# A change to a kernel

A Trainium2 kernel in raw Bass. Each change is traced through the code before it is run; then its result is given, and at the end why.

## The inputs

From the reference program:

~~~python
D_MODEL = 1024
BATCH = 1
SEQ = 128
DEPTH = 2
DEC_BATCH = 1
DEC_SEQ = 1024
PAST_LEN = 128
GRID_W = 64
EPS = 1e-6
D_A = 512
SHORT_K = 3
EMB_DIM = 33
FILT_ORDER = 64
DECAY_TARGET = 1e-2
FAST_DECAY_PCT = 0.3
SLOW_DECAY_PCT = 1.5
MIN_DECAY = math.log(DECAY_TARGET) / SLOW_DECAY_PCT
MAX_DECAY = math.log(DECAY_TARGET) / FAST_DECAY_PCT
N_HEADS_B = 8
Q_RANK = 256
KV_RANK = 256
NOPE_DIM = 64
ROPE_DIM = 32
V_DIM = 64
ROPE_BASE = 10000.0
D_B = N_HEADS_B * V_DIM
QK_DIM = NOPE_DIM + ROPE_DIM
ATTN_SCALE = 1.0 / math.sqrt(QK_DIM)
Q_BLOCK = 128
D_C = 1024
N_GROUPS_C = 8
G_C = D_C // N_GROUPS_C
N_EVEN = (DEPTH + 1) // 2
N_ODD = DEPTH // 2
IN_E = 4 * D_A + Q_RANK + KV_RANK + ROPE_DIM + D_B
SPLIT_E = [3 * D_A, 4 * D_A, 4 * D_A + Q_RANK, 4 * D_A + Q_RANK + KV_RANK, 4 * D_A + Q_RANK + KV_RANK + ROPE_DIM]
kernel_name = 'hybrid_hyena_mla_fnet_prefix_step'
~~~

The reference program's inputs, by name, type and shape:

~~~text
x_prompt: float32 [1, 128, 1024]
x_sample: float32 [1, 1024, 1024]
c: float32 [1, 1024]
cache_ckv: float32 [1, 1, 128, 256]
cache_krope: float32 [1, 1, 128, 32]
c_ctx: float32 [1024]
norm_g: float32 [2, 1024]
w_mod: float32 [2, 1024, 3072]
b_mod: float32 [2, 3072]
w_in_e: float32 [1, 1024, 3104]
conv_w: float32 [1, 3, 1536]
conv_b: float32 [1, 1536]
filt_w1: float32 [1, 33, 64]
filt_b1: float32 [1, 64]
filt_w2: float32 [1, 64, 64]
filt_b2: float32 [1, 64]
filt_w3: float32 [1, 64, 1024]
hyena_skip: float32 [1, 512]
q_norm_g: float32 [1, 256]
kv_norm_g: float32 [1, 256]
w_uq: float32 [1, 256, 768]
w_ukv: float32 [1, 256, 1024]
w_out_e: float32 [1, 1024, 1024]
w_in_o: float32 [1, 1024, 2048]
fnet_w: float32 [1, 8, 128, 128]
w_out_o: float32 [1, 1024, 1024]
final_g: float32 [1024]
~~~

## The kernel

This version passes the check below. Parts that the changes do not touch are left out, as marked.

~~~python
import math
from contextlib import ExitStack
import numpy as np
import concourse.bass as bass
from concourse import mybir
F32 = mybir.dt.float32
F32R = mybir.dt.float32r
ALU = mybir.AluOpType
ACT = mybir.ActivationFunctionType
P = 128
D = 1024
KT = D // P
LS, LP = 1024, 128
TOK = LS + LP
NT = TOK // P
PROMPT = NT - 1
# ... lines 17 to 20 left out
CA = DA // P
# ... lines 22 to 24 left out
HEADS, NOPE, ROPE, VD, RANK = 8, 64, 32, 64, 256
QK = NOPE + ROPE
SCALE = 1.0 / math.sqrt(QK)
PAST = 128
KEYS = PAST + LS
ALLKEYS = KEYS + LP
KS3 = KEYS // 3
# ... lines 32 to 38 left out
STEP_BANK = [{"q0": 3, "q1": 6, "q2": 7, "k0": 1, "k1": 0, "k2": 2, "k3": 3}, {"q0": 3, "q1": 4, "q2": 5, "k0": 1, "k1": 0, "k2": 2, "k3": 3}]
OUT_BANK = [5, 2, 5, 2, 5, 2, 5, 5, 4]
R_BMOD, R_NG, R_CW, R_CB, R_SKIP, R_ALL = 0, 48, 64, 100, 112, 116
# ... lines 42 to 45 left out
def build(nc, T):
    ctx = ExitStack()
    with ctx:
        place = [0]
        def sb(name, width, also_rounded=False):
            base = (nc.sbuf_base + 63) // 64 * 64 + 4 * place[0]
            place[0] += (width + 7) // 8 * 8
            plain = nc.alloc_sbuf_tensor_at(name, [P, width], F32, offset=base)
            return (plain, nc.alloc_sbuf_tensor_at(name + "_r", [P, width], F32R, offset=base)) if also_rounded else plain
        def sem(name):
            return ctx.enter_context(nc.semaphore(name))
        def sems(name, n):
            return [sem(f"{name}{i}") for i in range(n)]
        def split(ap, a):
            return ap.rearrange("p (a b) -> p a b", a=a)
        H, H_r = sb("H", 18432, True)
        H2 = 9216
        SCR, SCR_r = sb("SCR", 9600, True)
        WR, WR_r = sb("WR", 5120, True)
        KV, KV_r = sb("KV", 12544, True)
        WX, WX_r = sb("WX", 1024, True)
        KR_, VR = KV[:, 0:7424], KV[:, 7424:12544]
        bank = ctx.enter_context(nc.psum_tensor("bank", [P, 8, 512], F32))
# ... lines 69 to 82 left out
        rope_q = sb("rope_q", LS)
        kro = split(sb("kro", 10 * ROPE)[:, :], 10)
        krs = split(sb("krs", 8 * ROPE)[:, :], 8)
        krr = split(sb("krr", 10 * ROPE)[:, :], 10)
        fw1 = sb("fw1", FO)
        fw2 = sb("fw2", FO)
        fb = sb("fb", 2)
        fw3 = sb("fw3", 2 * DA)
        tp = split(sb("tp", 2 * P)[:, :], 2)
        tpi = split(sb("tpi", 2 * P)[:, :], 2)
        ssq = sb("ssq", 3 * NT)
        rstd = sb("rstd", 3 * NT)
        ssq2 = sb("ssq2", 2 * NT)
        rstd2 = sb("rstd2", 2 * NT)
# ... lines 97 to 104 stand in the diff
        mod_rows2 = LATS[0:2, 0:6 * P]
        hT = [split(H_r[:, a:a + KT * TOK], KT) for a in (0, H2)]
        h_tmp = [KR_[:, 512 * i:512 * (i + 1)] for i in range(4)]
        w_lat_raw = split(VR[:, 0:KT * LAT], KT)
        w_lat = [split(WR_r[:, 768:5120], KT), split(KV_r[:, 7424:7424 + KT * LAT], KT)]
        sd = H[:, 0:NT * 2 * DA].rearrange("p (t s n) -> p t s n", t=NT, s=2)
        zz = H[:, H2:H2 + NK * 4 * DA].rearrange("p (k q n) -> p k q n", k=NK, q=4)
        yT = split(H[:, 0:KT * TOK], KT)
        y1T = split(SCR[:, 0:KT * TOK], KT)
        wo_raw = [split(H[:, a:a + KT * D], KT) for a in (H2, 0)]
        wo_hi = [[KV_r[:, D * k:D * (k + 1)] for k in range(KT)], [H_r[:, D * k:D * (k + 1)] for k in range(KT, 2 * KT)]]
        wo_lo = [[SCR_r[:, 4096 + D * k:4096 + D * (k + 1)] for k in range(5)] + [WX_r[:, :], WR_r[:, 0:D], WR_r[:, D:2 * D]],
                 [H_r[:, D * k:D * (k + 1)] for k in range(KT)]]
        y_in = [yT, y1T]
# ... lines 119 to 122 left out
        u1 = SCR[:, 0:TOK]
        vt = SCR[:, TOK:2 * TOK]
        x0 = SCR[:, 2 * TOK:3 * TOK]
        ga = SCR[:, 3 * TOK:4 * TOK]
        gb = SCR[:, 4 * TOK:5 * TOK]
        f_z = KR_[:, 4864:4864 + TOK]
        f_x = KR_[:, 6144:6144 + TOK]
        f_r = KR_[:, 0:TOK]
        f_h = [split(SCR[:, 1024 * i:1024 * (i + 1)], 2) for i in range(2)]
        f_mag = [split(SCR[:, 2048 + 1024 * i:3072 + 1024 * i], 2) for i in range(2)]
        norm_rows = WX[0:1, 0:2 * DA]
        ks = split(SCR[:, 0:2048], 4)
        vs = split(SCR[:, 2048:4096], 4)
        kp = split(SCR[:, 4096:6144], 4)
        vp = split(SCR[:, 6144:8192], 4)
# ... lines 138 to 147 stand in the diff
        o_raw = [split(WR[:, 1024 * i:1024 * (i + 1)], KT) for i in (0, 2)]
        o_lo = [split(WR_r[:, 1024 * i:1024 * (i + 1)], KT) for i in (0, 2)]
        o_hi = [split(WR_r[:, 1024 * i:1024 * (i + 1)], KT) for i in (1, 3)]
        decay = [WR[:, 2048 + DA * t:2048 + DA * (t + 1)] for t in range(6)] + [VR[:, 4608:5120], SCR[:, 8832:8832 + DA], WX[:, 0:DA]]
        tf = [WR[:, 2048 * i:2048 * (i + 1)].rearrange("p (q n k) -> p q n k", q=4, n=NK) for i in range(2)]
# ... lines 153 to 165 stand in the diff
        vtm = split(VR[:, 0:NT * DA], NT)
        vall = split(VR[:, :], 10)
        uT = VR[:, 0:TOK]
        sg = VR[:, TOK:2 * TOK]
        ab = split(VR[:, 2304:4608], NT)
        xo = split(KV[:, 0:NT * D], NT)
        fgb = KV[:, 9216:10240]
# ... lines 173 to 178 stand in the diff
        yt = KR_[:, 5676:6828]
        cg = SCR[:, 9216:9472]
        tlp = split(KR_[:, 7084:7340], 2)
        consts_made = sem("consts_made")
        vec_in, small_in, wlat_in, ckc_in = sem("vec_in"), sem("small_in"), sem("wlat_in"), sem("ckc_in")
# ... lines 184 to 191 left out
        kr_rot, kr_T, kr_cp = sem("kr_rot"), sem("kr_T"), sem("kr_cp")
# ... lines 193 to 199 left out
        dec_in, fh_mm, fh_made, fh_zero, sd_made = (sem(n) for n in ("dec_in", "fh_mm", "fh_made", "fh_zero", "sd_made"))
        nrm_mm, nrm_made, nrm_cp, nrm_T, sd_diff, z_in = (sem(n) for n in ("nrm_mm", "nrm_made", "nrm_cp", "nrm_T", "sd_diff", "z_in"))
        tf_in = sems("tf_in", 2)
        k_mm, k_cp, v_mm, v_cp, kp_made, z_made = (sem(n) for n in ("k_mm", "k_cp", "v_mm", "v_cp", "kp_made", "z_made"))
        fh_mag = sem("fh_mag")
        ti_in, vx_in, i_mm, i_done = sems("ti_in", 2), sems("vx_in", 2), sem("i_mm"), sem("i_done")
        wv_in, wq_in, v_all_mm, v_all_cp = sem("wv_in"), sems("wq_in", 2), sem("v_all_mm"), sem("v_all_cp")
# ... lines 207 to 213 stand in the diff
        y_his, y_los = sem("y_his"), sem("y_los")
        uw_his, uw_los, gw_his, gw_los = sem("uw_his"), sem("uw_los"), sem("gw_his"), sem("gw_los")
        g_mm, g_add = sem("g_mm"), sem("g_add")
        tl_in = sem("tl_in")
# ... lines 218 to 223 left out
        dve_done, pool_done = sem("dve_done"), sem("pool_done")
        block = ctx.enter_context(nc.Block())
        class Chain:
            def __init__(self, eng, s):
                self.eng, self.s, self.n, self.i, self.per, self.k = eng, s, 0, None, 0, 0
            def loop(self, i, per):
                self.i, self.per, self.k = i, per, 0
# ... lines 231 to 243 left out
        def _(sp):
            sp.dma_start(vec_rows[0:R_ALL, :], T["vecs"]).then_inc(vec_in, 16)
            sp.dma_start(cond_rows[0:16, :], T["cond"]).then_inc(vec_in, 16)
            for d, src in ((fw1[0:EMB, :], T["f_w1"]), (fw2[0:FO, :], T["f_w2"]), (fb[0:FO, :], T["f_b"]), (f_z[0:EMB, :], T["zT"])):
                sp.dma_start(d, src).then_inc(z_in, 16)
            for i in range(3):
                sp.dma_start(wm[i], T["w_mod"][i]).then_inc(wm_in[i], 16)
            for t in range(NT):
                src = T["x_prompt"] if t == PROMPT else T["x_sample"][t * P:(t + 1) * P, :]
                sp.dma_start(xs[:, t, :], src).then_inc(x_in[t], 16)
# ... lines 254 to 273 left out
            def w_load(j, ahead, used, c):
                src = T["w_in"][j, ahead:CA][bass.ds(c, 1)].rearrange("a p k n -> p a k n")
                sp.wait_ge(d_mm, c * 5 + (used + 1))
                sp.dma_start(w_raw[j % 3].unsqueeze(1), src).then_inc(wr_in[j], 16)
            def m_load(m, ahead, c):
                src = T["w_mod2"][ahead:CA, m][bass.ds(c, 1)].rearrange("a p k n -> p a k n")
                sp.wait_ge(wm_used, c * 3 + (6 + m + 3 * ahead))
                sp.dma_start(wm2.unsqueeze(1), src).then_inc(wm_in[0], 16)
# ... lines 282 to 297 left out
            for a, b in ((0, 6), (6, 7), (7, 8)):
                sp.dma_start(decay[a] if b == a + 1 else WR[:, 2048:5120], T["decay"][:, a:b, :].rearrange("p t n -> p (t n)")).then_inc(dec_in, 16)
# ... lines 300 to 302 left out
            sp.dma_start(tf[0], T["tf"][0]).then_inc(tf_in[0], 16)
            sp.dma_start(w_v, T["w_v"]).then_inc(wv_in, 16)
            sp.wait_ge(fh_made, 4)
            sp.dma_start(tf[1], T["tf"][1]).then_inc(tf_in[1], 16)
# ... lines 307 to 312 stand in the diff
            sp.wait_ge(z_made, NK + 1)
            for s in (2, 3):
                sp.dma_start(ti[s], T["ti"][:, s]).then_inc(ti_in[1], 16)
            for m in (sp_v, sp_x, sp_g):
                sp.wait_ge(m, 16 * (CA + 1))
            for c in range(2):
                sp.dma_start(vf_in[c], T["sp_v"][c]).then_inc(vx_in[c], 16)
                sp.dma_start(xg_in[c], T["sp_x"][c]).then_inc(vx_in[c], 16)
            for c in range(2, CA):
                sp.wait_ge(i_done, c - 1)
# ... lines 323 to 331 stand in the diff
            with sp.Fori(1, HEADS // 2) as i:
                for s in range(2):
                    sp.wait_ge(pj_mm, i * 14 + (7 * s - 7))
                    sp.dma_start(w_q[s].unsqueeze(1), T["w_q"][bass.ds(i * 2 + s, 1)].rearrange("a p k n -> p a k n")).then_inc(wq_in[s], 16)
                    sp.dma_start(w_k[s].unsqueeze(1), T["w_k"][bass.ds(i * 2 + s, 1)].rearrange("a p k n -> p a k n")).then_inc(wq_in[s], 16)
                sp.wait_ge(o_cp, i * 18 + 1)
                sp.dma_start(sgate.unsqueeze(1), T["sp_g"][bass.ds(i, 1)].rearrange("a p n -> p a n")).then_inc(sg_in, 16)
            sp.wait_ge(o_cp, NT * HEADS + 1)
            def x_load(t):
                src = T["x_prompt"] if t == PROMPT else T["x_sample"][t * P:(t + 1) * P, :]
                sp.dma_start(xr[t % 4], src).then_inc(x_in[t], 16)
# ... lines 343 to 357 left out
            with sp.Fori(1, GROUPS) as i:
                for j in range(2):
                    sp.wait_ge((u_mm, gt_mm)[j], i)
                    sp.dma_start(o_raw[j].unsqueeze(1), T["w_io"][j, bass.ds(i, 1)].rearrange("a p k n -> p a k n")).then_inc(ow_in[j], 16)
                    if j == 0:
                        sp.wait_ge(csw_mm, i)
                        sp.dma_start(fw.unsqueeze(1), T["fnet_w"][bass.ds(i, 1)].rearrange("a p n -> p a n")).then_inc(fw_in, 16)
# ... lines 365 to 371 left out
            for t in range(NT):
                sp.wait_ge(out_ready, t + 1)
                dst = T["y_prompt"] if t == PROMPT else T["y_sample"][t * P:(t + 1) * P, :]
                sp.dma_start(dst, xo[:, t, :]).then_inc(st_out, 16)
# ... lines 376 to 378 left out
        def _(pe):
            def product(out, pairs):
                for n, (l, r) in enumerate(pairs):
                    last = nc.tensor.matmul(out, l, r, start=(n == 0), stop=(n == len(pairs) - 1))
                return last
            def product3(out, pairs):
                return product(out, [(l[a], r[b]) for l, r in pairs for a, b in ((0, 0), (0, 1), (1, 0))])
            pe.wait_ge(consts_made, 3)
# ... lines 387 to 396 left out
            for n in range(6):
# ... lines 398 to 403 left out
                product(bank[0:2, n % 3, :], [(cond[:, k, :], wm[n % 3][:, k, :]) for k in range(KT)]).then_inc(wm_used, 1)
# ... lines 405 to 452 left out
            with pe.Fori(0, CA) as c:
                for j in range(5):
# ... lines 455 to 465 left out
                    if j in (0, 1, 3):
# ... lines 467 to 475 left out
                        product(bank[0:2, 7, 0:2 * P], [(cond[:, k, :], wm2[:, k, :]) for k in range(KT)]).then_inc(wm_used, 1)
# ... lines 477 to 480 left out
                    if j == 2:
# ... lines 482 to 489 left out
                        nc.tensor.transpose(bank[:, 6, 0:P], vt[:, LS:TOK], ident[:, :]).then_inc(v_T6, 1)
# ... lines 491 to 503 left out
            for t in range(NT):
                if t >= 3:
                    pe.wait_ge(fh_made, t - 2)
# ... lines 507 to 512 left out
            pe.wait_ge(fh_made, NT)
            pe.wait_ge(sd_made, NT)
            pe.wait_ge(sd_diff, NT)
            for kt in range(NK):
                s = kt % 2
                pe.wait_ge(tf_in[s], 16 * (kt // 2 + 1))
                if kt:
                    pe.wait_ge(k_cp, kt)
# ... lines 521 to 523 left out
                if kt:
                    pe.wait_ge(v_cp, kt)
# ... lines 526 to 540 left out
            def inverse(c, kts):
                b0 = (4, 0)[c % 2]
# ... lines 543 to 547 left out
                if kts[-1] == NK - 1:
                    product(bank[:, b0 + 2, 0:P], [(yp[:, q, c * P:(c + 1) * P], tpi[:, q, :]) for q in range(2)]).then_inc(i_mm, 1)
# ... lines 550 to 559 left out
            for c in range(2, CA):
                pe.wait_ge(i_done, c - 1)
                inverse(c, range(NK))
            pe.wait_ge(i_done, CA - 1)
            pe.wait_ge(wv_in, 16)
            def gate_row(l, n, b):
                pe.wait_ge(dg_made, 4 * l + n + 1)
                nc.tensor.matmul(bank[:, b, :], ones[:, :], diag[l][n % 2], start=True, stop=True).then_inc(dg_mm, 1)
            for t in range(10):
                if t >= 2:
                    pe.wait_ge(v_all_cp, t - 1)
                product(bank[:, 6 + t % 2, :], [(keysT[:, k, t * P:(t + 1) * P], w_v[:, k, :]) for k in range(2)]).then_inc(v_all_mm, 1)
                if t % 2 and t < 8:
# ... lines 573 to 579 stand in the diff
                for s in range(2):
                    def project(s, *steps):
                        for name in steps:
                            if name == STEPS[s][0]:
                                pe.wait_ge(wq_in[s], i * 32 + 32)
                            if name == "q2" and s:
                                pe.wait_ge(o_cp, i * 18 + 8)
                            if name == "k2" and s:
                                pe.wait_ge(o_cp, i * 18 + 7)
                            if name == "k3":
                                pe.wait_ge(pj_q, i * 6 + (3 * s + 1))
                            n = int(name[1])
                            wt, src, m = (w_q[s], cqT, P) if name[0] == "q" else (w_k[s], keysT, NOPE)
                            a, w = KS3 * n, KS3 if n < 3 else P
                            product(bank[0:m, STEP_BANK[s][name], 0:w], [(wt[:, k, 0:m], src[:, k, a:a + w]) for k in range(2)]).then_inc(pj_mm, 1)
                    def scores(t):
                        if t >= 2:
# ... lines 597 to 616 stand in the diff
                                last = nc.tensor.transpose(bank[:, 3 * (t % 2) + n - 7, KS3:KS3 + P], px[t % 2][:, n * P:(n + 1) * P], ident[:, :])
                            last.then_inc(pt_mm_d, 1)
                        if t == 0:
                            pe.wait_ge(pj_q, i * 6 + (3 * s + 3))
                        for n in range(7 if t < PROMPT else 1):
                            last = nc.tensor.transpose(bank[:, 6 + n // 4, n % 4 * P:(n % 4 + 1) * P], px[t % 2][:, n * P:(n + 1) * P], ident[:, :])
                        last.then_inc(pt_mm_a, 1)
                    def outputs(s, t):
                        u = 9 * s + t
                        pe.wait_ge(pt_cp_a, i * 18 + (u + 2))
                        if t == 7:
                            pe.wait_ge(o_cp, i * 18 + (u + 1))
                            if s == 0:
                                pe.wait_ge(pj_q, i * 6 + 6)
# ... lines 631 to 643 stand in the diff
                        project(0, "q1", "q2", "k3")
                    else:
                        outputs(0, PROMPT - 1)
                        outputs(0, PROMPT)
                    pe.wait_ge(pj_k, i * 8 + (4 * s + 4))
                    scores(1)
                    probs_T(0)
                    for t in range(1, NT):
# ... lines 652 to 659 left out
                        if t == 1 and s == 0:
                            pe.wait_ge(v_pair, i + 1)
# ... lines 662 to 667 left out
            pe.wait_ge(o_cp, NT * HEADS + 1)
# ... lines 669 to 694 left out
            def fourier(g, first=False, final=False):
# ... lines 696 to 752 left out
                product(bank[:, 7, 0:P], [(ab[:, PROMPT, q * P:(q + 1) * P], tlp[:, q, :]) for q in range(2)]).then_inc(y_mm, 1)
# ... lines 754 to 760 left out
        def _(act):
# ... lines 762 to 768 left out
            def layer_input():
                for e in range(24):
# ... lines 771 to 777 left out
                    nc.scalar.activation(tmp, bank[:, 1 + e % 6, 0:w], ACT.Identity, scale=gsc[:, k, grp:grp + 1],
                                         bias=modc[:, k, grp:grp + 1]).then_inc(h_full, 1)
# ... lines 780 to 782 left out
            def next_input(t):
# ... lines 784 to 786 left out
                for k in range(KT):
                    last = nc.scalar.activation(xr[t % 4][:, k * P:(k + 1) * P], bank[:, 6 - 2 * (t % 2) + k // 4, k % 4 * P:(k % 4 + 1) * P], ACT.Identity,
                                                scale=gsc[:, 8 + k, grp:grp + 1], bias=modc[:, 24 + k, grp:grp + 1])
# ... lines 790 to 827 left out
            nc.scalar.copy(w_lat[0], w_lat_raw).then_inc(wl_hi, 1)
            for n in range(6):
                act.wait_ge(wm_used, n + 1)
                nc.scalar.copy(mod_rows[:, n * 512:(n + 1) * 512], bank[0:2, n % 3, :]).then_inc(mr_cp, 1)
            act.wait_ge(mod_made, 2)
            layer_input()
            def w_split_hi(j, c, used):
# ... lines 835 to 837 left out
                nc.scalar.copy(w_hi[j % 3], w_raw[j % 3]).then_inc(w_his, 1)
            act.wait_ge(l_T, 1)
            nc.scalar.copy(keysT[:, :, 0:P], split(bank[:, 6, 0:2 * P], 2)).then_inc(l_cp, 1)
            for t in range(NT + 1):
                if t < NT:
# ... lines 843 to 845 left out
                    for j in range(2):
                        last = nc.scalar.activation(junk_l[j], bank[:, 2 * (t % 2) + j, 0:RANK], ACT.Square,
                                                    accum_out=ssq2[:, 2 * t + j:2 * t + j + 1])
                    last.then_inc(l_sq, 1)
                if t:
                    act.wait_ge(l_T, t + 1)
                    src = bank[:, 4 + (t - 1) % 2, :].rearrange("p (a k n) -> p a k n", a=2, k=2)
                    nc.scalar.copy(cqT[:, :, (t - 1) * P:t * P], src[:, 0])
                    nc.scalar.copy(keysT[:, :, t * P:(t + 1) * P], src[:, 1]).then_inc(l_cp, 1)
# ... lines 855 to 857 left out
            nc.scalar.copy(kT[1][64:96, :], bank[0:ROPE, 0:3, :].rearrange("p a n -> p (a n)")[:, 0:ALLKEYS]).then_inc(kr_cp, 1)
            def spill(c, ready, n, buf, dst, s):
                act.wait_ge(ready, c + n)
                act.dma_start(T[dst][bass.ds(c, 1)].rearrange("a p n -> p a n"), buf.unsqueeze(1)).then_inc(s, 16)
# ... lines 862 to 864 left out
            def mod_row(c, m):
                act.wait_ge(wm_used, c * 3 + (7 + m))
                nc.scalar.copy(mod_rows2[:, 2 * P * m:2 * P * (m + 1)], bank[0:2, 7, 0:2 * P]).then_inc(mr_cp, 1)
            def hyena_input(c, last):
                for j, (dst, m0) in enumerate(((u1, 4), (vt, 8), (x0, 0))):
# ... lines 870 to 880 left out
                    nc.scalar.activation(split(dst, 3), bank[:, 3 * (j % 2):3 * (j % 2) + 3, 0:T3], ACT.Identity, scale=col[:, bass.ds(c + (R_CW + 12 + m0), 1)],
                                         bias=col[:, bass.ds(c + (R_CB + m0), 1)]).then_inc(d_mid, 1)
                    if j < 2:
                        mod_row(c, j)
                for odd in range(2):
                    act.wait_ge((v_T6, v_T7)[odd], c * (2 - odd) + 1)
                    nc.scalar.copy(vtm[:, NK * odd:NK * (odd + 1), bass.ds(c * P, P)], split(bank[:, 6 + odd, :], NK)).then_inc((v_rel6, v_rel7)[odd], 1)
                act.wait_ge(v_T6, c * 2 + 2)
                nc.scalar.copy(vtm[:, PROMPT, bass.ds(c * P, P)], bank[:, 6, 0:P]).then_inc(v_rel6, 1)
# ... lines 890 to 904 left out
            for t in range(NT):
                act.wait_ge(fh_made, t + 1)
# ... lines 907 to 910 left out
            act.wait_ge(fh_made, NT)
            nc.scalar.copy(split(norm_rows, 2), bank[0:1, 6:8, :]).then_inc(nrm_cp, 1)
            for kt in range(NK):
                act.wait_ge(k_mm, kt + 1)
                if kt:
                    act.wait_ge(z_made, kt)
# ... lines 917 to 919 left out
                nc.scalar.copy(ks, bank[:, 0:4, :]).then_inc(k_cp, 1)
                act.wait_ge(v_mm, kt + 1)
                nc.scalar.copy(vs, bank[:, 4:8, :]).then_inc(v_cp, 1)
            act.wait_ge(k_mm, NK + 1)
            act.wait_ge(z_made, NK)
            nc.scalar.copy(ks[:, 0:2, :], bank[:, 0:2, :])
            nc.scalar.copy(vs[:, 0:2, :], bank[:, 2:4, :]).then_inc(k_cp, 1)
# ... lines 927 to 947 stand in the diff
                    for t in range(NT):
                        u = 9 * s + t
                        if t == 0:
                            act.wait_ge(pt_mm_d, i * 16 + (8 * s + 1))
                            act.wait_ge(o_mm, i * 18 + (9 * s + 1))
                            nc.scalar.copy(pT[0][:, 7:9, :], bank[:, 0:2, KS3:KS3 + P]).then_inc(pt_cp_d, 1)
                            exps(1)
                        act.wait_ge(pt_mm_a, i * 18 + (u + 1))
                        act.wait_ge(o_mm, i * 18 + (u if t >= 2 else 9 * s + 1))
                        if t < PROMPT:
                            nc.scalar.copy(pT[t % 2][:, 0:7, :].rearrange("p a n -> p (a n)"), banks(6, 2, 0, 7 * P)).then_inc(pt_cp_a, 1)
                            if t:
# ... lines 960 to 968 stand in the diff
            o_split_hi(0, 0)
            def fourier(g, first=False, last=False):
                act.wait_ge(csw_mm, g + 1)
                nc.scalar.copy(csw[:, :], bank[:, 7, 0:256]).then_inc(csw_cp, 1)
# ... lines 973 to 975 left out
                nc.scalar.copy(split(uT, 3), bank[:, 0:3, 0:T3]).then_inc(u_cp, 1)
# ... lines 977 to 981 left out
                for n in (1, 3):
                    act.wait_ge(ab_mm, g * 5 + (n + 1))
                    nc.scalar.copy(ab[:, 2 * n:2 * n + 2, :], split(bank[:, 7, :], 2)).then_inc(ab_o, 1)
# ... lines 985 to 990 left out
                nc.scalar.copy(cd[:, 1, :], bank[:, 6, 0:FQ]).then_inc(cd_cp, 1)
# ... lines 992 to 997 left out
        def _(dve):
            link = Chain(dve, dve_done)
            tscal, stt, tt_ = nc.vector.tensor_scalar, nc.vector.scalar_tensor_tensor, nc.vector.tensor_tensor
# ... lines 1001 to 1009 left out
            def gains(l):
                stt(gsc[:, 8 * l:8 * l + 8, :], modc[:, 24 * l + 8:24 * l + 16, :], 1.0,
                    col[:, R_NG + 8 * l:R_NG + 8 * l + 8].unsqueeze(2).broadcast_to([P, KT, 2]), ALU.add, ALU.mult).then_inc(mod_made, 1)
            dve.wait_ge(z_in, 64)
            for n in range(2):
# ... lines 1015 to 1020 left out
                tscal(f_x[0:FO, :], f_x[0:FO, :], PI_IN, -PI_IN, ALU.min, ALU.max).then_inc(f_red, 1)
            def normalise(l, dst, src):
                for t in range(NT):
                    dve.wait_ge(x_rs, NT * l + t + 1)
                    tscal(dst[:, t, :], src[:, t, :], rstd[:, NT * l + t:NT * l + t + 1], None, ALU.mult).then_inc(x_n, 1)
            def layer_input():
                for e in range(24):
# ... lines 1028 to 1035 left out
                    tt_(hT[1][:, k, a:a + w], tmp, hT[0][:, k, a:a + w].bitcast(F32), ALU.subtract).then_inc(h_lo, 1)
            dve.wait_ge(wl_hi, 1)
            tt_(w_lat[1], w_lat_raw, w_lat[0].bitcast(F32), ALU.subtract).then_inc(wl_lo, 1)
# ... lines 1039 to 1064 left out
            def w_split_lo(j, c):
                dve.wait_ge(w_his, c * 5 + (j + 1))
                tt_(w_lo[j % 3], w_raw[j % 3], w_hi[j % 3].bitcast(F32), ALU.subtract).then_inc(w_los, 1)
# ... lines 1068 to 1078 left out
            def hyena_input(c, final):
                link.loop(c, 3)
                for j, (dst, m0) in enumerate(((u1, 4), (vt, 8), (x0, 0))):
# ... lines 1082 to 1084 left out
                    tap(dst, 3 * (j % 2), col[:, bass.ds(c + (R_CW + 24 + m0), 1)], True).then_inc(d_rel[j], 1)
                    if j == 1:
                        dve.wait_ge(d_rel[1], c + 1)
                        tt_(vt, vt, u1, ALU.mult).then_inc(v_ready, 1)
# ... lines 1089 to 1091 left out
                tt_(x0, x0, ga, ALU.mult).then_inc(xg_ready, 1)
# ... lines 1093 to 1095 left out
                tt_(modc[:, bass.ds(c * 6 + 24, 6), :], split(bank[:, 7, 0:12], 6),
                    col[:, bass.ds(c * 6 + (R_BMOD + 24), 6)].unsqueeze(2).broadcast_to([P, 6, 2]), ALU.add).then_inc(mod_made, 1)
# ... lines 1098 to 1106 left out
            for t in range(NT):
# ... lines 1108 to 1113 left out
                tt_(f, bank[:, b:b + 2, :], decay[t].unsqueeze(1).broadcast_to([P, 2, DA]), ALU.mult).then_inc(fh_made, 1)
                dve.wait_ge(fh_made, t + 1)
# ... lines 1116 to 1119 left out
                tt_(sd[:, t, 1, :], f[:, 0, :], f[:, 1, :], ALU.subtract).then_inc(sd_diff, 1)
            dve.wait_ge(nrm_T, 1)
            nc.vector.reciprocal(rnorm[:, :], bank[:, 7, 0:2 * CA]).then_inc(nrm_made, 1)
            for kt in range(NK):
                dve.wait_ge(v_cp, kt + 1)
                tt_(vp[:, 0:2, :], vs[:, 0:2, :], vs[:, 2:4, :], ALU.add)
                link(tt_(vp[:, 2:4, :], vs[:, 0:2, :], vs[:, 2:4, :], ALU.subtract))
                dve.wait_ge(kp_made, kt + 1)
# ... lines 1128 to 1133 left out
                tt_(zz[:, kt, 2:4, :], kp[:, 0::2, :], kp[:, 1::2, :], ALU.subtract).then_inc(z_made, 1)
# ... lines 1135 to 1140 left out
            for c in range(CA):
# ... lines 1142 to 1148 left out
                link(stt(vf[:, LS:TOK], bank[:, 4 - 4 * s + 2, 0:P], rnorm[:, CA + c:CA + c + 1], vf[:, LS:TOK], ALU.mult, ALU.add))
                tt_(yT[:, c, :], vf, xg_in[s], ALU.mult).then_inc(i_done, 1)
            def gate_diag(l, n):
                if n >= 2:
                    dve.wait_ge(dg_mm, 4 * l + n - 1)
                for a in range(4):
                    last = tscal(diag[l][n % 2][:, a * P:(a + 1) * P], ident[:, :], modc[:, 24 * l + 16 + 4 * (n % 2) + a, n // 2:n // 2 + 1], None, ALU.mult)
# ... lines 1156 to 1159 left out
                        dve.wait_ge(dg_mm, 4 * l + n - 1)
                        nc.vector.tensor_copy(gateb[:, (n - 2) // 2, n % 2 * 512:(n % 2 + 1) * 512], bank[:, b[n - 2], :]).then_inc(gb_cp, 1)
                    if n < 4:
                        gate_diag(l, n)
# ... lines 1164 to 1173 stand in the diff
                        dve.wait_ge(pj_mm, i * 14 + (7 * s + 1 + STEPS[s].index(name)))
                        b, a = STEP_BANK[s][name], KS3 * n
                        w = min(KS3, LS - a)
                        if n:
                            dve.wait_ge(pj_q, i * 6 + (3 * s + n))
                        nc.vector.tensor_copy(qT[s][0:NOPE, a:a + KS3], bank[0:NOPE, b, 0:KS3])
                        if w < KS3:
                            nc.vector.tensor_copy(qT[s][64:96, a + w:a + KS3], bank[64:96, b, w:KS3])
# ... lines 1182 to 1230 stand in the diff
            link.end(HEADS // 2)
            def wo_split_lo(l, h, ks):
                a = slice(512 * h, 512 * (h + 1))
                for k in ks:
                    dve.wait_ge(wo_his, 16 * l + 8 * h + k + 1)
                    tt_(wo_lo[l][k][:, a], wo_raw[l][:, k, a], wo_hi[l][k][:, a].bitcast(F32), ALU.subtract).then_inc(wo_los, 1)
            def out_los(l):
                def y_lo(t):
# ... lines 1239 to 1242 left out
                    tt_(lo, y_in[l][:, :, t * P:(t + 1) * P], hi.bitcast(F32), ALU.subtract).then_inc(y_los, 1)
# ... lines 1244 to 1247 left out
                for t in range(NT):
# ... lines 1249 to 1258 left out
                    if l == 0:
# ... lines 1260 to 1265 left out
                        tscal(x, x, rstd[:, NT + t:NT + t + 1], None, ALU.mult).then_inc(x_n, 1)
            def next_lo(t):
                dve.wait_ge(h_hi, 12 + t + 1)
                a = slice(t * P, (t + 1) * P)
                tt_(hT[1][:, :, a], split(xr[t % 4], KT), hT[0][:, :, a].bitcast(F32), ALU.subtract).then_inc(h_lo, 1)
            def o_split_lo(j, g):
                dve.wait_ge((uw_his, gw_his)[j], g + 1)
                tt_(o_lo[j], o_raw[j], o_hi[j].bitcast(F32), ALU.subtract).then_inc((uw_los, gw_los)[j], 1)
            out_los(0)
            o_split_lo(0, 0)
            def fourier(g, first=False, final=False):
# ... lines 1277 to 1296 left out
                tt_(y1T[:, bass.ds(g, 1), LS:TOK].rearrange("p a n -> p (a n)"), bank[:, 7, 0:P], sg[:, LS:TOK], ALU.mult).then_inc(y_rel, 1)
# ... lines 1298 to 1302 left out
                tt_(y1T[:, bass.ds(g, 1), 0:LS].rearrange("p a n -> p (a n)"), yt[:, 0:LS], sg[:, 0:LS], ALU.mult).then_inc(y_done, 1)
# ... lines 1304 to 1307 left out
            link.end(GROUPS)
            out_los(1)
            dve.wait_ge(fg_in, 16)
            for t in range(NT):
                dve.wait_ge(x_rs, 2 * NT + t + 1)
                stt(xo[:, t, :], xo[:, t, :], rstd[:, 2 * NT + t:2 * NT + t + 1], fgb, ALU.mult, ALU.mult).then_inc(out_ready, 1)
        @block.gpsimd
        def _(pool):
            link = Chain(pool, pool_done)
            link(nc.gpsimd.memset(ident[:, :], 0.0))
            nc.gpsimd.affine_select(out=ident[:, :], in_=ident[:, :], compare_op=ALU.not_equal, fill=1.0, base=0,
# ... lines 1319 to 1325 stand in the diff
            def row_norms(l):
                for t in range(NT):
                    a = NT * l + t
                    pool.wait_ge(x_sq, a + 1)
# ... lines 1330 to 1334 left out
            for t in range(NT):
                pool.wait_ge(fh_made, t + 1)
                if t in (0, PROMPT):
                    pool.wait_ge(fh_zero, 1 + t // PROMPT)
                nc.gpsimd.tensor_tensor(sd[:, t, 0, :], f_h[t % 2][:, 0, :], f_h[t % 2][:, 1, :], ALU.add).then_inc(sd_made, 1)
            pool.wait_ge(sp_g, 16 * (CA + 1))
            for kt in range(NK):
                pool.wait_ge(k_cp, kt + 1)
# ... lines 1343 to 1349 stand in the diff
            row_norms(2)
def tables():
    f = np.float32
    out = {}
# ... lines 1354 to 1361 left out
    zs, ds = positions(LS)
# ... lines 1363 to 1428 left out
def kernel(**inputs):
# ... lines 1430 to 1433 left out
    T = {n: nc.dram_tensor(f"{n}_in", a.shape, F32, kind="ExternalInput").ap() for n, a in arrays.items()}
    for n, shape in OUTS.items():
        T[n] = nc.dram_tensor(f"{n}_out", shape, F32, kind="ExternalOutput").ap()
    for n in SPILLS:
        T[n] = nc.dram_tensor(f"{n}_rows", (CA, P, TOK), F32, kind="Internal").ap()
    T["sp_1"] = nc.dram_tensor("sp_1_rows", (NT, P, D), F32, kind="Internal").ap()
# ... lines 1440 to 1443 left out
~~~

## The check

Each version is built for the chip and then run in the instruction-level simulator with its race detector on. The run must end, and the outputs must be finite and agree with the reference within bounds. A version can fail by a data race, a semaphore race, a deadlock, NaN or inf, wrong values, a read of memory that it has not written, or a refusal by the build. The simulator fills memory that was never written with NaN and refuses most reads of bytes that still belong to an earlier tile.

## Change 1, to the kernel above

~~~diff
--- before.py
+++ after.py
@@ -97,8 +97,6 @@
         rnorm = sb("rnorm", 2 * CA)
         amax = sb("amax", 2)
         nmax = sb("nmax", 2)
-        rsum = sb("rsum", 2)
-        rinv = sb("rinv", 2)
         wm = [split(H[:, 4096 * i:4096 * (i + 1)], KT) for i in range(3)]
         mod_rows = KR_[64:66, 0:3 * D]
         wm2 = split(WR[:, 2048:4096], KT)
@@ -138,10 +136,23 @@
         yp = split(WX[:, 0:1024], 2)
         ti = [split(m, 4) for m in (WR[:, 0:2048], WR[:, 2048:4096], SCR[:, 0:2048], SCR[:, 2048:4096])]
         qT = [SCR[:, TOK * i:TOK * (i + 1)] for i in range(2)]
+        q_lo = [SCR_r[:, TOK * i:TOK * (i + 1)] for i in range(2)]
+        def q_hi(s, a, b):
+            if s == 0:
+                return [(WR_r[:, a:b], a, b)]
+            out = []
+            if a < LS:
+                e = min(b, LS)
+                out.append((WX_r[:, a:e], a, e))
+            if b > LS:
+                out.append((WR_r[:, 4864:4864 + b - LS], LS, b))
+            return out
         px = [SCR[:, TOK * (2 + i):TOK * (3 + i)] for i in range(2)]
         pT = [split(SCR[:, TOK * (4 + i):TOK * (5 + i)], NT) for i in range(2)]
         sgate = SCR[:, TOK * 6:TOK * 7]
-        vpair = split(SCR[:, TOK * 7:TOK * 7 + 10 * P], 10)
+        v_st = [[SCR[:, TOK * 7 + P * k:TOK * 7 + P * (k + 1)] for k in range(10)],
+                [H[:, 17408 + P * k:17408 + P * (k + 1)] for k in range(8)] + [SCR[:, 9344 + P * k:9344 + P * (k + 1)] for k in range(2)]]
+        v_st_parts = [(0, split(SCR[:, TOK * 7:TOK * 7 + 10 * P], 10), 0, 10), (1, split(H[:, 17408:18432], 8), 0, 8), (1, split(SCR[:, 9344:9600], 2), 8, 10)]
         w_raw = [split(SCR[:, 5 * TOK + 1024 * i:5 * TOK + 1024 * (i + 1)], KT) for i in range(3)]
         w_lo = [split(SCR_r[:, 5 * TOK + 1024 * i:5 * TOK + 1024 * (i + 1)], KT) for i in range(3)]
         w_hi = [split(m, KT) for m in (WX_r[:, :], WR_r[:, 0:1024], WR_r[:, 1024:2048])]
@@ -153,13 +164,15 @@
         vf_in = [SCR[:, 4096 + TOK * i:4096 + TOK * (i + 1)] for i in range(2)]
         xg_in = [SCR[:, 4096 + TOK * (2 + i):4096 + TOK * (3 + i)] for i in range(2)]
         w_v = split(H[:, 17408:18432], 2)
-        w_q = [split(WR[:, 1024 + 256 * i:1280 + 256 * i], 2) for i in range(2)]
-        w_k = [split(WR[:, 1536 + 128 * i:1664 + 128 * i], 2) for i in range(2)]
-        rtmp = WR[:, 1792:2176]
+        w_q = [split(WR[:, 4096 + 256 * i:4352 + 256 * i], 2) for i in range(2)]
+        w_k = [split(WR[:, 4608 + 128 * i:4736 + 128 * i], 2) for i in range(2)]
+        rtmp = WR[:, 3712:4096]
+        rec = WR[:, 4992:5120]
+        k_hi = [WR_r[:, TOK + 1280 * i:TOK + 1280 * (i + 1)] for i in range(2)]
         fw = WR[:, 4096:4224]
         csw = WR[:, 4224:4480]
         gateb = split(LATS[:, :], 2)
-        diag = [[WR[:, 4608:5120], m] for m in (WR[:, 4096:4608], VR[:, 4608:5120])]
+        diag = [[SCR[:, 4608:5120], SCR[:, 5120:5632]], [WR[:, 4608:5120], VR[:, 4608:5120]]]
         junk = [H[:, 16384 + 1024 * i:16384 + 1024 * (i + 1)] for i in range(2)]
         junk_l = [SCR[:, 256 * i:256 * (i + 1)] for i in range(2)]
         ckc = VR[:, 4352:4608]
@@ -173,6 +186,7 @@
         cqT = split(KR_[:, 0:2304], 2)
         keysT = split(KR_[:, 2304:4864], 2)
         kT = [KR_[:, 4864 + 1280 * i:6144 + 1280 * i] for i in range(2)]
+        k_lo = [KV_r[:, 4864 + 1280 * i:6144 + 1280 * i] for i in range(2)]
         tl = KR_[:, 0:16 * FQ].rearrange("p (n q k) -> p n q k", n=NK, q=4)
         cd = split(KR_[:, 4128:4644], 2)
         tt = split(KR_[:, 4644:5676], 4)
@@ -207,7 +221,8 @@
         dg_made, dg_mm, gb_cp = sem("dg_made"), sem("dg_mm"), sem("gb_cp")
         pj_mm, pj_q, pj_k = sem("pj_mm"), sem("pj_q"), sem("pj_k")
         v_pair, pads_made = sem("v_pair"), sem("pads_made")
-        s_mm, s_max, s_exp, p_norm = sem("s_mm"), sem("s_max"), sem("s_exp"), sem("p_norm")
+        kr_los, pk_his, pq_his, pq_los = (sem(n) for n in ("kr_los", "pk_his", "pq_his", "pq_los"))
+        s_mm, s_max, s_exp = sem("s_mm"), sem("s_max"), sem("s_exp")
         pt_mm_a, pt_mm_d, pt_cp_a, pt_cp_d = sem("pt_mm_a"), sem("pt_mm_d"), sem("pt_cp_a"), sem("pt_cp_d")
         o_mm, o_cp, sg_in = sem("o_mm"), sem("o_cp"), sem("sg_in")
         wo_in, wo_his, wo_los = sems("wo_in", 2), sem("wo_his"), sem("wo_los")
@@ -307,6 +322,10 @@
             for s in range(2):
                 sp.wait_ge(v_mm, s + 1)
                 sp.dma_start(tf[s], T["tf"][2 + s]).then_inc(tf_in[s], 16)
+            sp.wait_ge(fh_made, NT)
+            for s in range(2):
+                sp.dma_start(w_q[s], T["w_q"][s]).then_inc(wq_in[s], 16)
+                sp.dma_start(w_k[s], T["w_k"][s]).then_inc(wq_in[s], 16)
             for s in range(2):
                 sp.wait_ge(v_mm, NK - 1 + s)
                 sp.dma_start(ti[s], T["ti"][:, s]).then_inc(ti_in[0], 16)
@@ -323,9 +342,6 @@
                 sp.dma_start(vf_in[c % 2], T["sp_v"][c]).then_inc(vx_in[c % 2], 16)
                 sp.dma_start(xg_in[c % 2], T["sp_x"][c]).then_inc(vx_in[c % 2], 16)
             sp.wait_ge(i_done, CA)
-            for s in range(2):
-                sp.dma_start(w_q[s], T["w_q"][s]).then_inc(wq_in[s], 16)
-                sp.dma_start(w_k[s], T["w_k"][s]).then_inc(wq_in[s], 16)
             sp.dma_start(sgate, T["sp_g"][0]).then_inc(sg_in, 16)
             for h in range(2):
                 sp.dma_start(wo_raw[0][:, :, 512 * h:512 * (h + 1)], T["w_oe"][:, :, 512 * h:512 * (h + 1)]).then_inc(wo_in[h], 16)
@@ -573,7 +589,7 @@
                     gate_row(0, t // 2, t // 2)
             pe.wait_ge(v_all_cp, 10)
             pe.wait_ge(gb_cp, 4)
-            pe.wait_ge(pads_made, 1)
+            pe.wait_ge(kr_los, 4)
             for m in (pt_cp_a, o_cp, o_mm):
                 pe.sem_inc(m, 1)
             with pe.Fori(0, HEADS // 2) as i:
@@ -597,20 +613,24 @@
                             pe.wait_ge(s_exp, i * 18 + (9 * s + t - 1))
                             pe.wait_ge(pt_cp_d, i * 16 + (8 * s + t - 1))
                         b0 = 3 * (t % 2)
-                        q = qT[s][:, t * P:(t + 1) * P]
+                        if t % 3 == 0:
+                            pe.wait_ge(pq_los, i * 6 + (3 * s + t // 3 + 1))
+                        a = slice(t * P, (t + 1) * P)
+                        q = (q_hi(s, a.start, a.stop)[0][0], q_lo[s][:, a])
+                        k = (k_hi[s], k_lo[s])
                         if t < PROMPT:
                             for n in range(3):
                                 if n == 1 and t == 1:
                                     pe.wait_ge(o_cp, i * 18 + (9 * s + 1))
                                 if n == 2 and t > 2:
                                     pe.wait_ge(o_cp, i * 18 + (9 * s + t - 1))
-                                last = nc.tensor.matmul(bank[:, b0 + n, 0:KS3], q, kT[s][:, n * KS3:(n + 1) * KS3], start=True, stop=True)
+                                last = product3(bank[:, b0 + n, 0:KS3], [(q, [m[:, n * KS3:(n + 1) * KS3] for m in k])])
                         else:
-                            last = nc.tensor.matmul(bank[:, b0, 0:P], q, kT[s][:, KEYS:ALLKEYS], start=True, stop=True)
+                            last = product3(bank[:, b0, 0:P], [(q, [m[:, KEYS:ALLKEYS] for m in k])])
                         last.then_inc(s_mm, 1)
                     def probs_T(t):
                         u = 9 * s + t
-                        pe.wait_ge(p_norm, i * 18 + (u + 1))
+                        pe.wait_ge(s_exp, i * 18 + (u + 1))
                         pe.wait_ge(pt_cp_a, i * 18 + (u + 1))
                         if t < PROMPT:
                             for n in range(7, 9):
@@ -631,13 +651,12 @@
                         o = bank[:, OUT_BANK[t], KS3:KS3 + P]
                         if t < PROMPT:
                             pe.wait_ge(pt_cp_d, i * 16 + (8 * s + t + 1))
-                            last = product(o, [(vpair[:, kt, :], pT[t % 2][:, kt, :]) for kt in range(9)])
+                            last = product(o, [(v_st[s][kt], pT[t % 2][:, kt, :]) for kt in range(9)])
                         else:
-                            last = product(o, [(vpair[:, 9, :], pT[t % 2][:, 0, :])])
+                            last = product(o, [(v_st[s][9], pT[t % 2][:, 0, :])])
                         last.then_inc(o_mm, 1)
                     if s == 0:
                         project(0, "q0", "k0", "k1", "k2")
-                    pe.wait_ge(pj_q, i * 6 + (3 * s + 1))
                     pe.wait_ge(pj_k, i * 8 + (4 * s + 3))
                     scores(0)
                     if s == 0:
@@ -927,21 +946,37 @@
             for t in range(10):
                 act.wait_ge(v_all_mm, t + 1)
                 nc.scalar.copy(vall[:, t, :], bank[:, 6 + t % 2, :]).then_inc(v_all_cp, 1)
+            act.wait_ge(consts_made, 5)
+            act.wait_ge(i_done, CA)
+            for m in range(2):
+                nc.scalar.copy(k_hi[m][64:P, :], kT[m][64:P, :]).then_inc(kr_cp, 1)
+            act.wait_ge(pads_made, 1)
+            for h in range(2):
+                for m, a, b in q_hi(h, 0, TOK):
+                    last = nc.scalar.copy(m[QK:P], qT[h][QK:P, a:b])
+                last.then_inc(kr_cp, 1)
             with act.Fori(0, HEADS // 2) as i:
                 def keys(s, *parts):
                     for n in parts:
                         name = f"k{n}"
                         act.wait_ge(pj_mm, i * 14 + (7 * s + 1 + STEPS[s].index(name)))
                         a, w = KS3 * n, KS3 if n < 3 else P
-                        nc.scalar.copy(kT[s][0:NOPE, a:a + w], bank[0:NOPE, STEP_BANK[s][name], 0:w]).then_inc(pj_k, 1)
-                keys(0, 0, 1, 2)
+                        nc.scalar.copy(k_hi[s][0:NOPE, a:a + w], bank[0:NOPE, STEP_BANK[s][name], 0:w]).then_inc(pk_his, 1)
+                def query_his(s, *parts):
+                    for n in parts:
+                        act.wait_ge(pj_q, i * 6 + (3 * s + n + 1))
+                        for m, a, b in q_hi(s, KS3 * n, KS3 * (n + 1)):
+                            last = nc.scalar.copy(m[0:QK], qT[s][0:QK, a:b])
+                        last.then_inc(pq_his, 1)
+                keys(0, 0)
+                query_his(0, 0)
+                keys(0, 1, 2)
                 for s in range(2):
                     def exps(t):
                         act.wait_ge(s_max, i * 18 + (9 * s + t + 1))
                         b0 = 3 * (t % 2)
                         src, dst = (bank[:, b0:b0 + 3, 0:KS3], split(px[t % 2], 3)) if t < PROMPT else (bank[:, b0, 0:P], px[t % 2][:, 0:P])
-                        nc.scalar.activation(dst, src, ACT.Exp, scale=SCALE, bias=nmax[:, t % 2:t % 2 + 1],
-                                             accum_out=rsum[:, t % 2:t % 2 + 1]).then_inc(s_exp, 1)
+                        nc.scalar.activation(dst, src, ACT.Exp, scale=SCALE, bias=nmax[:, t % 2:t % 2 + 1]).then_inc(s_exp, 1)
                     exps(0)
                     if s == 0:
                         keys(0, 3)
@@ -960,9 +995,12 @@
                                 exps(t + 1)
                         else:
                             nc.scalar.copy(pT[t % 2][:, 0, :], bank[:, 6, 0:P]).then_inc(pt_cp_a, 1)
+                        if t == 0:
+                            query_his(s, 1, 2)
                         if s == 0 and t == PROMPT - 1:
                             keys(1, 0)
                     if s == 0:
+                        query_his(1, 0)
                         keys(1, 1, 2, 3)
             act.wait_ge(o_cp, NT * HEADS + 1)
             out_his(0)
@@ -1164,10 +1202,23 @@
             dve.wait_ge(i_done, CA)
             dve.wait_ge(st_state, 32)
             gate_rows(0, range(4))
+            for m in range(2):
+                dve.wait_ge(kr_cp, m + 2)
+                tt_(k_lo[m][64:P, :], kT[m][64:P, :], k_hi[m][64:P, :].bitcast(F32), ALU.subtract).then_inc(kr_los, 1)
+            for h in range(2):
+                dve.wait_ge(kr_cp, h + 4)
+                for m, a, b in q_hi(h, 0, TOK):
+                    last = tt_(q_lo[h][QK:P, a:b], qT[h][QK:P, a:b], m[QK:P].bitcast(F32), ALU.subtract)
+                last.then_inc(kr_los, 1)
             dve.wait_ge(v_all_cp, 10)
+            for s, m, a, b in v_st_parts:
+                last = nc.vector.memset(m[:, :, (1 - s) * VD:(2 - s) * VD], 1.0)
+            link(last)
             with dve.Fori(0, HEADS // 2) as i:
-                link.loop(i, 2 * (3 + 2 * NT))
-                nc.vector.tensor_copy(vpair, vall[:, :, bass.ds(i * P, P)]).then_inc(v_pair, 1)
+                link.loop(i, 2 * (3 + 3 * NT))
+                for s, m, a, b in v_st_parts:
+                    last = nc.vector.tensor_copy(m[:, :, s * VD:(s + 1) * VD], vall[:, a:b, bass.ds(i * P + s * VD, VD)])
+                last.then_inc(v_pair, 1)
                 def queries(s, *parts):
                     for n in parts:
                         name = f"q{n}"
@@ -1182,49 +1233,62 @@
                         tt_(qT[s][64:96, a:a + w], bank[64:96, b, 0:w], rope_q[64:96, a:a + w], ALU.mult)
                         link(tt_(rtmp[64:96, 0:w], bank[96:128, b, 0:w], rope_q[96:128, a:a + w], ALU.mult))
                         tt_(qT[s][64:96, a:a + w], qT[s][64:96, a:a + w], rtmp[64:96, 0:w], ALU.add).then_inc(pj_q, 1)
+                def query_los(s, *parts):
+                    for n in parts:
+                        dve.wait_ge(pq_his, i * 6 + (3 * s + n + 1))
+                        for m, a, b in q_hi(s, KS3 * n, KS3 * (n + 1)):
+                            last = tt_(q_lo[s][0:QK, a:b], qT[s][0:QK, a:b], m[0:QK].bitcast(F32), ALU.subtract)
+                        last.then_inc(pq_los, 1)
+                def key_los(s, *parts):
+                    for n in parts:
+                        dve.wait_ge(pk_his, i * 8 + (4 * s + n + 1))
+                        a, w = KS3 * n, KS3 if n < 3 else P
+                        tt_(k_lo[s][0:NOPE, a:a + w], bank[0:NOPE, STEP_BANK[s][f"k{n}"], 0:w], k_hi[s][0:NOPE, a:a + w].bitcast(F32), ALU.subtract).then_inc(pj_k, 1)
                 queries(0, 0)
+                key_los(0, 0)
+                query_los(0, 0)
+                key_los(0, 1, 2)
                 for s in range(2):
                     def maxima(t):
                         dve.wait_ge(s_mm, i * 18 + (9 * s + t + 1))
+                        if t >= 2 or s:
+                            dve.wait_ge(s_exp, i * 18 + (9 * s + t - 1 if t >= 2 else 9))
                         b0, m = 3 * (t % 2), t % 2
                         src = bank[:, b0:b0 + 3, 0:KS3] if t < PROMPT else bank[:, b0, 0:P]
                         link(nc.vector.tensor_reduce(amax[:, m:m + 1], src, mybir.AxisListType.XY if t < PROMPT else mybir.AxisListType.X, ALU.max))
                         tscal(nmax[:, m:m + 1], amax[:, m:m + 1], -SCALE, None, ALU.mult).then_inc(s_max, 1)
-                    def norm(t):
-                        m, w = t % 2, KEYS if t < PROMPT else P
-                        dve.wait_ge(s_exp, i * 18 + (9 * s + t + 1))
-                        link(nc.vector.reciprocal(rinv[:, m:m + 1], rsum[:, m:m + 1]))
-                        tscal(px[m][:, 0:w], px[m][:, 0:w], rinv[:, m:m + 1], None, ALU.mult).then_inc(p_norm, 1)
                     def outputs(s, t):
                         dve.wait_ge(o_mm, i * 18 + (9 * s + t + 2))
-                        r, a = slice(s * VD, (s + 1) * VD), t * P
-                        tt_(yT[r, bass.ds(i + CA, 1), a:a + P].rearrange("p a n -> p (a n)"), bank[r, OUT_BANK[t], KS3:KS3 + P], sgate[r, a:a + P], ALU.mult).then_inc(o_cp, 1)
+                        r, sums, a = slice(s * VD, (s + 1) * VD), slice((1 - s) * VD, (2 - s) * VD), t * P
+                        o = bank[:, OUT_BANK[t], KS3:KS3 + P]
+                        dve.wait_ge(o_cp, i * 18 + (9 * s + t + 1))
+                        link(nc.vector.reciprocal(rec[r], o[sums]))
+                        link(tt_(rec[r], rec[r], sgate[r, a:a + P], ALU.mult))
+                        tt_(yT[r, bass.ds(i + CA, 1), a:a + P].rearrange("p a n -> p (a n)"), o[r], rec[r], ALU.mult).then_inc(o_cp, 1)
                     maxima(0)
                     if s == 0:
                         queries(0, 1)
-                        norm(0)
+                        key_los(0, 3)
                         queries(0, 2)
                         dve.wait_ge(sg_in, i * 16 + 16)
                     else:
                         outputs(0, PROMPT - 1)
                         outputs(0, PROMPT)
-                        norm(0)
                     maxima(1)
-                    norm(1)
                     for t in range(1, PROMPT):
                         maxima(t + 1)
                         u = 9 * s + t
                         dve.wait_ge(pt_mm_d, i * 16 + (8 * s + t + 1))
                         dve.wait_ge(o_mm, i * 18 + (u if t >= 2 else 9 * s + 1))
                         nc.vector.tensor_copy(pT[t % 2][:, 7:9, :], bank[:, 3 * (t % 2):3 * (t % 2) + 2, KS3:KS3 + P]).then_inc(pt_cp_d, 1)
-                        if t == PROMPT - 1:
-                            norm(PROMPT)
-                            outputs(s, t - 1)
-                        else:
-                            outputs(s, t - 1)
-                            norm(t + 1)
+                        if t <= 2:
+                            query_los(s, t)
+                        outputs(s, t - 1)
                     if s == 0:
+                        key_los(1, 0)
                         queries(1, 0, 1, 2)
+                        query_los(1, 0)
+                        key_los(1, 1, 2, 3)
                     else:
                         outputs(1, PROMPT - 1)
                         outputs(1, PROMPT)
@@ -1319,7 +1383,10 @@
                                     pattern=[[-1, P]], channel_multiplier=1).then_inc(consts_made, 1)
             nc.gpsimd.memset(ones[:, :], 1.0).then_inc(consts_made, 1)
             nc.gpsimd.memset(half_neg[:, :], -0.5).then_inc(consts_made, 1)
-            pool.wait_ge(consts_made, 3)
+            for n, m in enumerate(kT):
+                pool.wait_ge(consts_made, 3 + n)
+                nc.gpsimd.memset(m[QK:P, :], 0.0).then_inc(consts_made, 1)
+            pool.wait_ge(consts_made, 5)
             def inverse_root(dst, src, n, width):
                 link(nc.gpsimd.tensor_scalar(src, src, 1.0 / n, EPS, ALU.mult, ALU.add))
                 return nc.gpsimd.tensor_tensor(dst, src, half_neg[:, 0:width], ALU.pow)
@@ -1343,7 +1410,7 @@
                 nc.gpsimd.tensor_tensor(kp[:, 0:2, :], ks[:, 0:2, :], ks[:, 2:4, :], ALU.add)
                 nc.gpsimd.tensor_tensor(kp[:, 2:4, :], ks[:, 0:2, :], ks[:, 2:4, :], ALU.subtract).then_inc(kp_made, 1)
             pool.wait_ge(i_done, CA)
-            for m in (qT[0], qT[1], kT[0], kT[1]):
+            for m in qT:
                 link(nc.gpsimd.memset(m[QK:P, :], 0.0))
             pool.sem_inc(pads_made, 1)
             row_norms(1)
~~~

### Trace

1. The hunks, in order.
 - Views: `rsum`, `rinv` go. New: `q_lo` (SCR 0:2304), `q_hi` (WR 0:1152; WX 0:1024 plus WR 4864:4992), `v_st` (SCR 8064:9344; H 17408:18432 plus SCR 9344:9600).
 - `w_q`, `w_k`, `rtmp` move in WR; `rec`, `k_hi` are new; `diag[0]` moves to SCR 4608:5632; `k_lo` aliases `kT`.
 - Semaphores: `p_norm` goes; `kr_los`, `pk_his`, `pq_his`, `pq_los` come.
 - SP: the first `w_q`/`w_k` loads move to after `fh_made` NT.
 - PE: `kr_los` 4 replaces `pads_made`; scores become `product3`; transposes wait on `s_exp`; outputs use `v_st`.
 - ACT: hi copies of keys and queries; `accum_out` dropped.
 - DVE: lo parts, ones blocks, division in `outputs`, a new wait in `maxima`.
 - Pool: `kT[QK:P]` zeroed at the start, `qT` later.

2. WR layout: q_hi 0:1152; k_hi 1152:2432 and 2432:3712; rtmp 3712:4096; w_q 4096:4608; w_k 4608:4864; q_hi tail 4864:4992; rec 4992:5120. These are disjoint and end at 5120. SCR: qT 0:2304, px 2304:4608, pT 4608:6912, sgate 6912:8064, v_st[0] 8064:9344, the v_st[1] tail 9344:9600. No overlap. `wo_raw[0]` is H 9216:17408, just below v_st[1].

3. Can the early `w_q` load hit live bytes? WR 4096:4864 held `decay`, whose last reader is before `fh_made` NT, which SP awaits. `tf` and `ti` stop at WR 4096. The old layer-0 `diag` sat at 4096:5120 and would have collided; it now sits in SCR 4608:5632, formerly `vf_in`/`xg_in`, written after `i_done` CA. pT takes those bytes only after PE passes `gb_cp` 4. Each `wq_in[s]` still receives 32 per trip, so `i*32+32` holds.

4. Are rows 96:128 of kT safe from the start? Pool memsets KR_ 4864:7424 there. Printed users: `f_z` rows 0:33, `f_x` rows 0:64, `h_tmp` columns 0:2048, rope rows 64:96. None meets it. The homes of `vec_rows` and `xs` are in left-out lines, so this stays a small uncertainty. For `consts_made`, each memset waits for 3 then 4, so PE's wait for 3 cannot be met by the later increments.

5. Start-up splits. ACT waits `consts_made` 5 and `i_done` CA, so ti (WR) and yp (WX) are no longer read. The printed `kT[1]` copy gives `kr_cp` 1; the new copies give 2, 3 (k) and 4, 5 (q pads). DVE waits `m + 2` = 2, 3 and `h + 4` = 4, 5, matching if the left-out lines add none. DVE raises `kr_los` to 4, PE waits 4. The pads need `pads_made`, which Pool raises after `i_done` CA without waiting for PE: no cycle. q_lo rows 96:128 become 0 - 0, and `queries` never writes those rows.

6. Keys, i=0, s=0. PE projects q0 to bank 3 and k0, k1, k2 to 1, 0, 2. ACT copies k0 (`pk_his` 1), waits `pj_q` 1, copies q part 0 (`pq_his` 1), then k1, k2. DVE: `queries(0, 0)`, `key_los(0, 0)`, `query_los(0, 0)`, `key_los(0, 1, 2)`. Each wait is fed by something earlier on the other engine. Could PE overwrite a key bank that DVE still reads? `pj_k` is now raised by DVE's subtraction, itself after ACT's read, and `scores(0)` waits `pj_k` 3. The removed `pj_q` wait is implied by `pq_los` 1.

7. k3 goes to bank 3. ACT does `exps(0)`, `keys(0, 3)`; DVE does `maxima(0)`, `queries(0, 1)`, `key_los(0, 3)`. PE waits `pj_k` 4 before `scores(1)`. That closes.

8. Does `query_los(s, 1)` at DVE t=1 come before PE needs it? `scores(3)` waits `pq_los` 2. DVE at t=1 needs `s_mm` 3, `pt_mm_d` 2 and `pq_his` 2; the last comes at ACT's t=0 tail, after `exps(1)` and the pT[0] copy. None needs `scores(3)`. Part 2 comes at t=2, before `scores(6)`. For s=1 the values are 4, 5, 6, raised in order; i=1 starts at 7 = 6+1. At t=8, s=1, `q_hi(1, 1024, 1152)` returns WR 4864:4992, which the part-2 split filled.

9. Head switch. ACT: `keys(1, 0)` at t=7, later `query_his(1, 0)`, then `keys(1, 1, 2, 3)`. DVE: `key_los(1, 0)`, `queries(1, 0, 1, 2)`, `query_los(1, 0)`, `key_los(1, 1, 2, 3)`. q2 and k2 need `o_cp` 8 and 7, reached by DVE's `outputs(0, 6)` inside the loop. `query_his(1, 0)` needs `pj_q` 4, from DVE's first query. PE's `scores(0)` waits `pj_k` 7, then `outputs(0, 7)` waits `pj_q` 6. No cycle appears in printed lines; the exact place of these projections is left out.

10. With `norm` gone, can px or nmax be overwritten early? `exps(t)` needs `s_max`, hence the matmul of `scores(t)`. The Trainium skill's TensorE page says matmuls complete in program order, so transposes of px issued before it are finished; `probs_T(t-2)` is the one that matters, and its order rests on left-out loop lines. nmax: `maxima(t)` waits `s_exp` 9s+t-1, which is `exps(t-2)`; for s=1, t=0 and 1 it waits 9, all of head 0. For the next i, DVE has already awaited the last `o_mm`.

11. Bank conflicts. `scores(t)` still waits `s_exp` and `pt_cp_d`. With t=3, bank 5 waits `o_cp` 2, after `outputs(0)` made both of its PSUM reads, since only the last instruction raises `o_cp`. At s=1, t=1, bank 4 waits `o_cp` 10, all nine outputs done. The transposes' `s_exp` wait comes after DVE's maxima through `s_max`. The Trainium skill's PSUM page counts read against read as a collision too: ACT's hi read and DVE's lo read of a key bank are ordered by `pk_his`, and ACT's `exps(t+1)` uses the other group from DVE's `outputs(t-1)`.

12. The division. For s=0, v_st columns 0:64 hold V, 64:128 ones; output rows 64:128 hold the sum of the same exponentials. `reciprocal(rec[0:64], o[64:128])` shifts partitions by 64, both starts on quadrant boundaries. Gate multiply: two SBUF inputs in the same quadrant. The final multiply has one PSUM and one SBUF input. s=1 mirrors it. The prompt uses v_st[s][9] likewise. rec reuse is fenced by `o_cp` 9s+t+1, at the first trip 1 from `pe.sem_inc`; the RAW steps by `link`.

13. Chain count per head: 3 queries, 9 maxima, 18 in outputs, 30 = 3+3*9; doubled, 60, as `link.loop` states. The ones memset's link precedes the loop.

14. v_st[1] takes w_v's bytes. Its last reader is the v_all product; DVE waits `v_all_cp` 10. In later trips the copy follows `outputs(1, PROMPT)`, so PE no longer reads v_st.

15. Operands of `product3` are all F32R names, and each is written through an F32R view. The three terms drop only lo*lo. Semaphores grow by three; the total is left out.

16. Weighing. No fault was found in printed lines. The riskiest accesses are the key banks read by two engines, closed by `pj_k` on DVE's subtraction, and the early kT memset and `kr_cp` base, which rest partly on unseen lines. The forecast is a pass, with a race from those unseen places as the main alternative.

Verdict before the run: it passes the check (chance of passing: 77 in 100).

### Result

The version passed the check.

## Why change 1 passed

A near version failed with a data race:

~~~text
RaceCondition: Single-core race (core 0)
WRITE(WR_53) without proper synchronization with prior op READ(WR_53) which is DVE instruction #421, but this WRITE is only synchronized with DVE instructions through #420.
Prior Instruction I-6229 : DVE TensorTensor out=[dt.float32@H_49_set:R[DVE_tmp_6234][[18432, 64], [1, 128]]] in=[dt.float32@bank_set+2944:[[4096, 64], [1, 128]], dt.float32@WR_53_set+4992:[[5120, 64], [1, 128]]] op=AluOpType.mult  update:S[o_cp]++1
Current Instruction I-6237 : DVE Reciprocal wait:S[o_mm]>=R[DVE_tmp_6211] out=[dt.float32@WR_53_set+4992:[[5120, 64], [1, 128]]] in=[dt.float32@bank_set+264576:[[4096, 64], [1, 128]]]  update:S[dve_done]++1
~~~

From that version to this one:

~~~diff
--- before.py
+++ after.py
@@ -1262,4 +1262,5 @@
                         r, sums, a = slice(s * VD, (s + 1) * VD), slice((1 - s) * VD, (2 - s) * VD), t * P
                         o = bank[:, OUT_BANK[t], KS3:KS3 + P]
+                        dve.wait_ge(o_cp, i * 18 + (9 * s + t + 1))
                         link(nc.vector.reciprocal(rec[r], o[sums]))
                         link(tt_(rec[r], rec[r], sgate[r, a:a + P], ALU.mult))
~~~

`rec` is one buffer per head half, reused for every output tile. In `outputs`, the final multiply reads `rec[r]` and raises only `o_cp`; it is not a `link`. The next call's reciprocal overwrites `rec[r]`. The line `dve.wait_ge(o_cp, i * 18 + (9 * s + t + 1))` orders the two. `pe.sem_inc` sets `o_cp` to 1 before the loop, so the first call passes, and each later call waits for the multiply before it.

The near version lacks that line, and its message names the pair. The prior read takes bank element 2944 = 5*512 + 384, which matches `OUT_BANK[7]`. The later write reads partition 64, element 2432 = 4*512 + 384, which matches `OUT_BANK[8]`. Both touch `WR` at 4992, rows 0 to 63, so this is `outputs(0, PROMPT - 1)` followed by `outputs(0, PROMPT)`. With the wait, that second call needs 9 = 1 + 8 finished outputs.

The deciding rule comes from the message: a later DVE write needs a wait or an explicit drain that covers the earlier DVE read. The `o_mm` wait does not cover it. The Trainium skill's VectorE page measures only stale reads after writes on this engine, so harm on the chip from this overwrite is not shown.

The trace in hindsight. The forecast was right. Step 12 decided it: "rec reuse is fenced by `o_cp` 9s+t+1", with the first value 1 from `pe.sem_inc`. It did not single out the back-to-back calls, and step 16 ranked the key banks and the early memset as riskier.

Step 3 is false in "formerly `vf_in`/`xg_in`": SCR 4608:5632 lies wholly in `vf_in` (4096:6400), while `xg_in` starts at 6400. The `i_done` closure is unaffected.

Steps 4, 5, 9, 10 and 15 rested partly on left-out lines. The result settles the early `kT` memset, the `kr_cp` base, the projection order, the `px` reuse and the semaphore total for the checker.

To carry over. When a change adds a scratch buffer reused by successive calls on one VectorE queue, check that a wait or an explicit drain covers the last read of the previous call, especially where two calls run with nothing between them and that last reader raises a different semaphore from the chain.
